# A change to a kernel

A Trainium2 kernel in raw Bass. Each change is traced through the code before it is run; then its result is given, and at the end why.

## The inputs

From the reference program:

~~~python
D_MODEL = 1024
BATCH = 1
SEQ = 512
DEPTH = 1
D_MIX = D_MODEL
D_A = D_MIX // 2
D_B = D_MIX - D_A
CHUNK = 128
H_A = 4
HD_A = D_A // H_A
H_B = 4
HD_B = D_B // H_B
CONV_W = 31
D_FF = 4 * D_MODEL
IN_COLS = 2 * D_A + 2 * D_B
EPS = 1e-6
HEAD_DIM = 64
DSA_HEADS = 8
DIFF_HEADS = 4
DIFF_DIM = 64
IDX_HEADS = 8
IDX_DIM = 64
TOPK_MAX = 256
D_FF_2 = 4 * D_MODEL
ROPE_THETA = 10000.0
Q_BLOCK = 128
NEG = -1e30
DSA_W = DSA_HEADS * HEAD_DIM
DIFF_W = DIFF_HEADS * 2 * DIFF_DIM
MIX_W = DSA_W + DIFF_W
IN_SIZES = (DSA_W, DSA_W, DSA_W,
            IDX_HEADS * IDX_DIM, IDX_DIM, IDX_HEADS,
            DIFF_W, DIFF_W, DIFF_W)
IN_COLS_2 = int(sum(IN_SIZES))
SPLIT_POINTS = tuple(int(v) for v in np.cumsum(IN_SIZES)[:-1])
f32 = jnp.float32
_drawn_inputs = setup_inputs
def setup_inputs(seed=0):
    out = dict(first_inputs(seed))
    for name, value in second_inputs(seed + 1).items():
        if name != "x":
            out[name + "_2"] = value
    return out
def setup_inputs(seed=0):
    import zlib
    import numpy as np
    out = dict(_drawn_inputs(seed))
    spreads = {}
    factors = {'sgu_ln_g': 9.54,
     'sgu_ln_b': 23.607,
     'conv_ln_b': 3.391,
     'g_post_mix_2': 3.989,
     'g_pre_mlp_2': 12.617,
     'g_post_mlp_2': 45.136,
     'g_diff_sub_2': 12.129,
     'lambda_q1_2': 43.528,
     'lambda_k1_2': 200.0,
     'lambda_q2_2': 2.781,
     'sgu_b': 3.059}
    for name, (base, spread) in spreads.items():
        noise = np.random.default_rng([zlib.crc32(name.encode()), seed]).standard_normal(out[name].shape)
        drawn = base * np.exp(spread * noise) if base else spread * noise
        out[name] = __import__('jax').numpy.asarray(drawn.astype(out[name].dtype))
    for name, factor in factors.items():
        out[name] = (out[name] * factor).astype(out[name].dtype)
    return out
~~~

## The kernel

This version passes the check below. Parts that the changes do not touch are left out, as marked.

~~~python
from contextlib import ExitStack
import math
import numpy as np
import concourse.bass as bass
from concourse import mybir
F32 = mybir.dt.float32
F32R = mybir.dt.float32r
ALU = mybir.AluOpType
ACT = mybir.ActivationFunctionType
P = 128
D = 1024
S = 512
KT = D // P
TB = S // P
FF = 4 * D
FT = FF // P
FH = FT // 2
TAPS = 31
PAD = TAPS - 1
POOL_TAPS = 10
# ... lines 21 to 24 left out
EPS = 1e-6
NEG = -1e30
TAKEN = -3e38
LAM_INIT = 0.8 - 0.6 * math.exp(0.0)
IDX_SCALE = (8 ** -0.5) * (64 ** -0.5)
# ... lines 30 to 36 stand in the diff
C_OUT1 = C_U + 4
C_FF1 = C_OUT1 + 8
C_IDXK = C_FF1 + 4 * FH
# ... lines 40 to 46 left out
C_FF2 = C_OUT2 + 8
CHUNKS = C_FF2 + 4 * FH
E_V, E_U, E_OUT1 = 8, 12, 16
E_FF1 = E_OUT1 + 16
# ... lines 51 to 55 left out
E_FF2 = E_OUT2 + 16
# ... lines 57 to 63 left out
PIECES = {20: 2, 21: 2, 24: 2, 27: 2, 30: 2, 31: 2, 32: 2}
# ... lines 65 to 75 left out
def pieces_at(n):
    if n < min(PIECES):
        return range(0)
    first = sum(PIECES.get(m, 3) for m in range(min(PIECES), n))
# ... lines 80 to 88 left out
    return n + 1 if n < DIFF_TILES else DIFF_TILES + 2 * (n - DIFF_TILES + 1)
def turns_of(n):
    return range(1 if n < DIFF_TILES else 2)
# ... lines 92 to 98 stand in the diff
NCOLS = _at
ROW_BS, ROW_LAM = 0, S
NROWS = S + 4 * HD
def build(nc, a):
    ctx = ExitStack()
    with ctx:
        place = [nc.sbuf_base + (-nc.sbuf_base) % 64]
        def size(shape):
            return 4 * int(np.prod(shape[1:]))
        def at(name, shape, dt, offset):
            return nc.alloc_sbuf_tensor_at(name, shape, dt, offset=offset)
        def sb(name, shape, dt=F32):
            offset = place[0]
            place[0] += size(shape) + (-size(shape)) % 32
            return at(name, shape, dt, offset)
# ... lines 114 to 120 stand in the diff
        wl = [sb(f"wl{i}", [P, 1024], F32R) for i in range(SLOTS)]
        uh_at = place[0]
        uh = sb("uh", [P, FH, S], F32R)
        ul_at = place[0]
        ul = sb("ul", [P, FH, S], F32R)
        ident = sb("ident", [P, P])
# ... lines 127 to 129 left out
        inv = sb("inv", [P, 2])
        eps = sb("eps", [P, TB])
        cols = sb("cols", [P, NCOLS])
        rb = sb("rb", [P, S])
# ... lines 134 to 139 stand in the diff
        tmp = [sb(f"tmp{i}", [P, S]) for i in range(4)]
        tmb = [sb(f"tmb{i}", [P, S]) for i in range(4)]
        ss2 = tmp[2]
        rb2 = ss
# ... lines 144 to 152 left out
        behind = place[0]
# ... lines 154 to 168 left out
        qa = at("qa", [P, 4, S], F32, uh_at + 24576)
        va = at("va", [P, TB, 512], F32, ul_at)
        vd = at("vd", [P, TB, 512], F32, ul_at + 8192)
# ... lines 172 to 178 stand in the diff
        sinr = at("sinr", [P, S], F32, behind + 12288)
        probs5 = at("probs5", [P, S], F32, behind + 8192)
        probs6 = at("probs6", [P, S], F32, behind + 14336)
        probs = [probs4[:, i] for i in range(4)] + [probs5[:], probs6[:]]
        pT = [[tmp[3], vd[:, 0]], [tmb[2], vd[:, 1]]]
        turn_bank = [3, 0]
# ... lines 185 to 192 stand in the diff
        sq_bank = [bank[6], bank[3]]
# ... lines 194 to 202 stand in the diff
            sem("cols_loaded"), sem("rows_loaded"), sem("sguw_loaded"), sem("tables_loaded"))
        raw_loaded = [sem(f"raw_loaded{i}") for i in range(SLOTS)]
        high_ready, split_ready, chunk_done = sem("high_ready"), sem("split_ready"), sem("chunk_done")
        slot_open = sem("slot_open")
        half_high, half_split = sem("half_high"), sem("half_split")
        consts_ready, table_loaded, sguw_masked = sem("consts_ready"), sem("table_loaded"), sem("sguw_masked")
        sums_done, sd_ready, rn_ready, bc_done, bc_used = (
            sem("sums_done"), sem("sd_ready"), sem("rn_ready"), sem("bc_done"), sem("bc_used"))
        xh_ready, xl_ready, sq_ready, sq_added = sem("xh_ready"), sem("xl_ready"), sem("sq_ready"), sem("sq_added")
        xg_ready, x1_ready, part_done, conv_pool = sem("xg_ready"), sem("x1_ready"), sem("part_done"), sem("conv_pool")
        x1_kept, tap_ready, first_even_done = sem("x1_kept"), sem("tap_ready"), sem("first_even_done")
        evacuated, down_out = sem("evacuated"), sem("down_out")
        dve_chain = sem("dve_chain")
# ... lines 216 to 222 left out
        mixa_high, mixa_low, mixb_high, mixb_low = (
            sem("mixa_high"), sem("mixa_low"), sem("mixb_high"), sem("mixb_low"))
        square_ready, uh_ready, ul_ready = sem("square_ready"), sem("uh_ready"), sem("ul_ready")
        natural_done, even_out_done = sem("natural_done"), sem("even_out_done")
        gain_ready, second_mean, lam_dots, x3_ready = (
            sem("gain_ready"), sem("second_mean"), sem("lam_dots"), sem("x3_ready"))
        tables_scaled, rope_step, rope_ready = sem("tables_scaled"), sem("rope_step"), sem("rope_ready")
        rope_moved = [sem("rope_moved_even"), sem("rope_moved_odd")]
        ki_ready, ki_moved, wi_transposed, wnat_ready = (
            sem("ki_ready"), sem("ki_moved"), sem("wi_transposed"), sem("wnat_ready"))
        logit_done, relu_out, score_step, top_step = (
            sem("logit_done"), sem("relu_out"), sem("score_step"), sem("top_step"))
        scores_done, shifted, exp_done, probs_ready, turned, pT_ready, pv_done, o_kept = (
# ... lines 236 to 246 stand in the diff
        @block.sync
        def _(sp):
            stream = a["wstream"]
            for k in range(KT):
                if k == 0:
                    sp.dma_start(raw[0][:, 0:512], stream[0][:, 0:512]).then_inc(half_loaded, 16)
                sp.dma_start(x[:, k], a["xT"][k]).then_inc(x_loaded[k], 16)
                if k == 3:
                    sp.dma_start(raw[0][:, 512:], stream[0][:, 512:]).then_inc(raw_loaded[0], 16)
                if k == 4:
                    sp.dma_start(raw[1][:], stream[1]).then_inc(raw_loaded[1], 16)
            for c in (2, 3):
                sp.dma_start(raw[c][:], stream[c]).then_inc(raw_loaded[c], 16)
# ... lines 260 to 268 left out
            def move_rope(g, dst, m):
                sp.wait_ge(rope_ready, g + 1)
                if g == 7:
                    sp.wait_ge(logit_done, 24)
# ... lines 273 to 281 left out
                if n in MOVES_AFTER:
                    g = MOVES_AFTER[n]
                    move_rope(g, (qa, ka)[g % 2], (g - 6) // 2)
# ... lines 285 to 305 stand in the diff
            nc.gpsimd.memset(mask[:], 0.0).then_inc(consts_ready, 1)
            nc.gpsimd.memset(center[:], -1.0 / P).then_inc(consts_ready, 1)
            pool.wait_ge(consts_ready, 3)
# ... lines 309 to 315 left out
            nc.gpsimd.memset(inv[:, 0:1], 1.0 / D).then_inc(consts_ready, 1)
            nc.gpsimd.memset(inv[:, 1:2], 1.0 / P).then_inc(consts_ready, 1)
# ... lines 318 to 416 left out
            for n in range(second_round * SLOTS, second_round * SLOTS + SLOTS):
                split_chunk(n)
                if n == C_FF2 + 3:
                    x4_squares()
# ... lines 421 to 433 stand in the diff
            def three(out, wh_, wl_, mh, ml, start, stop):
                mm(out, wh_, mh, start=start, stop=False)
                mm(out, wh_, ml, start=False, stop=False)
                return mm(out, wl_, mh, start=False, stop=stop)
            def chunk_transposed(s, out, mh, ml, operand=None, tiles0=0, start=True, stop=True, hooks={},
                                 tokens=slice(0, S)):
                for k in range(8):
                    if operand is not None:
                        pe.wait_ge(operand[0], operand[1] + k + 1)
                    ks = slice(k * P, k * P + P)
                    last = three(out, wh[s][:, ks], wl[s][:, ks], mh[:, tiles0 + k, tokens], ml[:, tiles0 + k, tokens],
                                 start and k == 0, stop and k == 7)
                    if k in hooks:
                        hooks[k]()
                last.then_inc(chunk_done, 1)
            def group_natural(n0, b0, before, between=()):
                for j in range(4):
                    s = (n0 + j) % SLOTS
                    pe.wait_ge(split_ready, n0 + j + 1)
                    for t in range(TB):
                        out = bank[(b0 + t) % 4][:]
                        ts = slice(t * P, t * P + P)
                        if j == 0:
                            pe.wait_ge(evacuated, before + t + 1)
                        for kk in range(2):
                            k = 2 * j + kk
                            ws = slice(kk * 512, kk * 512 + 512)
# ... lines 461 to 468 left out
            def several(n0, banks, tiles0, between=None, evacuated_before=None, lag=0):
                for turn in range(8 + lag * (len(banks) - 1)):
                    for c, b in enumerate(banks):
# ... lines 472 to 475 left out
                        ks = slice(k * P, k * P + P)
# ... lines 477 to 496 left out
            def norm_sums(i, src, which, ready, count, src2=None):
                if i >= 1:
                    pe.wait_ge(bc_used, i)
                pe.wait_ge(ready, count)
                for t in range(TB):
                    last = mm(NB[:, t:t + 1], src[:, t * P:t * P + P], inv[:, which:which + 1],
                              start=True, stop=True)
                if src2 is not None:
                    for t in range(TB):
                        last = mm(NB[:, 4 + t:5 + t], src2[:, t * P:t * P + P], inv[:, which:which + 1],
                                  start=True, stop=True)
                last.then_inc(sums_done, 1)
            def head_sums(h):
                at = 4 * (h % 2)
# ... lines 511 to 536 left out
            def norm_spread(i):
                pe.wait_ge(rn_ready, i + 1)
                r = rn1[:] if i == 6 else rn[:, 4:8] if i in (9, 11) else rn[:, 0:4]
                spread(NB, r).then_inc(bc_done, 1)
# ... lines 541 to 589 left out
            def out1_first(o):
# ... lines 591 to 597 left out
                for k in range(4):
                    pe.wait_ge(mixa_high, k + 1)
                    ws = slice(k * 256 + o % 2 * P, k * 256 + o % 2 * P + P)
                    mm(bank[o % 4][:], wh[n % SLOTS][:, ws], uh[:, k], start=k == 0, stop=False)
                    mm(bank[o % 4][:], wl[n % SLOTS][:, ws], uh[:, k], start=False, stop=False)
                for k in range(4):
                    pe.wait_ge(mixa_low, k + 1)
                    ws = slice(k * 256 + o % 2 * P, k * 256 + o % 2 * P + P)
                    last = mm(bank[o % 4][:], wh[n % SLOTS][:, ws], ul[:, k], start=False, stop=k == 3)
                last.then_inc(chunk_done if o % 2 else first_even_done, 1)
            def out1_heads(o, ks):
                for k in ks:
# ... lines 610 to 615 left out
                    ws = slice(i * P, i * P + P)
# ... lines 617 to 622 left out
            def out1_last(o):
                n = C_OUT1 + 7
                if o == 0:
                    pe.wait_ge(split_ready, n + 1)
                    pe.wait_ge(mixb_low, 4)
                if o == 3:
                    pe.wait_ge(evacuated, E_OUT1 + 2 * KT)
                if o >= 4:
                    pe.wait_ge(xl_ready, KT + o - 3)
                ws = slice(o * P, o * P + P)
                last = three(bank[X1_BANKS[o % 4]][:], wh[n % SLOTS][:, ws], wl[n % SLOTS][:, ws], uh[:, 7], ul[:, 7],
                             True, True)
                last.then_inc(chunk_done if o == 7 else part_done, 1)
# ... lines 636 to 653 left out
            norm_spread(4)
            for o in range(4, 8):
# ... lines 656 to 679 stand in the diff
                            chunk_transposed((up0 + c) % SLOTS, bank[c][:], xh, xl)
                    dn0 = up0 + FH
# ... lines 682 to 701 stand in the diff
                    pe.wait_ge(down_out, 16)
                else:
# ... lines 704 to 761 left out
            def turn(n):
# ... lines 763 to 800 left out
            def out2_part(o, k, slot, out):
                pe.wait_ge(xl_ready, 3 * KT + (k + 4) % 8 + 1)
                ws = slice(k % 4 * 256 + o % 2 * P, k % 4 * 256 + o % 2 * P + P)
# ... lines 804 to 819 left out
            def project_part(c, k0, k1):
# ... lines 821 to 824 left out
                for k in range(k0, k1):
                    ks = slice(k * P, k * P + P)
# ... lines 827 to 853 left out
            def out2(m, ks):
# ... lines 855 to 860 left out
                for o in (2 * m, 2 * m + 1):
# ... lines 862 to 865 left out
                    if ks[-1] == 3:
                        last.then_inc(chunk_done if o % 2 else even_out_done, 1)
# ... lines 868 to 872 left out
            out2(3, range(4))
            pe.wait_ge(evacuated, E_OUT2 + 8 + 5)
# ... lines 875 to 936 stand in the diff
            act.dma_start(cols[:, 0:8], a["cols"][:, 0:8]).then_inc(gain1_loaded, 16)
            act.dma_start(cols[:, 8:], a["cols"][:, 8:]).then_inc(cols_loaded, 16)
            act.wait_ge(consts_ready, 11)
            A(soft[:, 0:1], eps[:, 0:1], ACT.Sqrt).then_inc(table_loaded, 1)
            def norm_sd(i):
                act.wait_ge(sums_done, i + 1 if i < 7 else i)
                A(sd[:, 0:TB], NB[:, 0:TB], ACT.Sqrt, bias=eps[:, 0:1]).then_inc(sd_ready, 1)
            def norm_sd_last(i):
                act.wait_ge(sums_done, i)
                A(sd[:, 0:TB], NB[:].rearrange("p (a b) -> p a b", a=TB)[:, :, 0], ACT.Sqrt).then_inc(sd_ready, 1)
            def norm_rb(i, out):
                act.wait_ge(bc_done, i + 1)
                A(out[:], NB[:], ACT.Copy).then_inc(bc_used, 1)
            squares = [0]
            def square(src, scale=1.0):
                i = squares[0]
                if i >= 2:
                    act.wait_ge(sq_added, i - 1)
                A(sq[i % 2][:], src, ACT.Square, scale=scale).then_inc(sq_ready, 1)
                squares[0] += 1
# ... lines 957 to 1046 left out
            def hidden(e0, u0):
                for h in range(2):
                    with act.Fori(0, FH // 4) as r:
                        for c in range(4):
                            act.wait_ge(evacuated, r * 4 + (e0 + h * FH + c + 1))
                            if u0 or h:
                                act.wait_ge(ul_ready, r * 4 + (u0 + h * FH + c - 3))
                            A(tmb[c][:], tmp[c][:], ACT.Square).then_inc(square_ready, 1)
                            A(uh[:, bass.ds(r * 4 + c, 1), :].rearrange("p a n -> p (a n)"), tmp[c][:], ACT.Square
                              ).then_inc(uh_ready, 1)
# ... lines 1057 to 1115 left out
            def exp(n):
                diff, h, tb = tile_of(n)
                N = (tb + 1) * P
                for e in range(2):
# ... lines 1120 to 1122 left out
                    A(probs[slot][:, 0:N], probs[slot][:, 0:N], ACT.Exp, scale=-1.0, bias=soft[:, slot:slot + 1],
                      accum_out=total).then_inc(exp_done, 1)
# ... lines 1125 to 1190 left out
            def keep_x4(k):
                act.wait_ge(xl_ready, 4 * KT + k + 1)
                A(x[:, k], x4_bank[k % 3][:], ACT.Copy).then_inc(x4_kept, 1)
            for k in range(KT):
                act.wait_ge(x4_ready, k + 1)
                A(xh[:, k], x4_bank[k % 3][:], ACT.Copy, scale=col("pre_mlp", k)).then_inc(xh_ready, 1)
                if k:
                    keep_x4(k - 1)
                    act.wait_ge(x4_kept, k)
                    square(x[:, k - 1])
            keep_x4(KT - 1)
            act.wait_ge(x4_kept, KT)
# ... lines 1203 to 1234 stand in the diff
            chain = [0]
            def link(ins):
                chain[0] += 1
                ins.then_inc(dve_chain, 1)
                dve.wait_ge(dve_chain, chain[0])
            def mul(out, p, q):
                return V.tensor_tensor(out, p, q, ALU.mult)
            squares = [0]
            lows = [0]
            def add_square(acc, first, out=None):
                i = squares[0]
                dve.wait_ge(sq_ready, i + 1)
                if first:
                    V.tensor_copy(acc[:], sq[i % 2][:]).then_inc(sq_added, 1)
                else:
                    dve.wait_ge(sq_added, i)
                    V.tensor_tensor((acc if out is None else out)[:], acc[:], sq[i % 2][:], ALU.add).then_inc(sq_added, 1)
                squares[0] += 1
# ... lines 1253 to 1297 left out
            def conv(taps):
                for i in range(steps[0], steps[0] + taps):
                    j, t = DVE_TAPS[i]
                    first = t - (POOL_TAPS if j == 3 else 0)
# ... lines 1302 to 1305 left out
                    acc = conv_acc[i % 2][:]
# ... lines 1307 to 1311 left out
                        ins = V.tensor_scalar(acc, src, w, col("conv_b", j), ALU.mult, ALU.add)
# ... lines 1313 to 1383 left out
            def out1_last(k):
                if k == 7:
                    dve.wait_ge(chunk_done, C_OUT1 + 8)
                else:
                    dve.wait_ge(part_done, 6 + k + 1)
                if k == 0:
                    dve.wait_ge(evacuated, E_OUT1 + 2 * KT)
                out = x1_bank[k % 4][:]
                V.tensor_tensor(out, out, x[:, k], ALU.add).then_inc(x1_ready, 1)
# ... lines 1393 to 1475 left out
            def x1_square(k):
                i = squares[0]
                dve.wait_ge(sq_ready, i + 1)
                if k == 0:
                    V.tensor_copy(NB[:], sq[i % 2][:]).then_inc(sq_added, 1)
                else:
                    dve.wait_ge(sq_added, i)
                    V.tensor_tensor(NB[:] if k < KT - 1 else ss[:], sq[i % 2][:], NB[:], ALU.add).then_inc(sq_added, 1)
# ... lines 1484 to 1486 left out
            for k in range(KT):
                if k < KT - 2:
                    out1_last(k + 2)
                x1_low(k)
# ... lines 1491 to 1523 stand in the diff
            dve.wait_ge(gain_ready, 1)
            for k in range(KT):
                down_tile(k, C_FF1 + 3 * FH, x, 8)
                low_part(k, x[:, k], fgp[:, k:k + 1])
                if k == 0:
                    dve.wait_ge(uh_ready, 2 * FH)
# ... lines 1530 to 1553 left out
            b0 = bank[0]
# ... lines 1555 to 1563 left out
            def rope_first(g, n, first):
# ... lines 1565 to 1569 left out
                cs = rope_tokens(g)
                mul(tmp[0][:, cs], first[:, cs], cosr[:, cs]).then_inc(rope_step, 1)
                mul(tmb[3][:, cs], first[:, cs], sinr[:, cs]).then_inc(evacuated, 1)
            def rope_second(g, n, second):
                dve.wait_ge(chunk_done, n + 2)
                cs = rope_tokens(g)
                mul(tmp[1][:, cs], second[:, cs], sinr[:, cs]).then_inc(rope_step, 1)
                mul(tmp[2][:, cs], second[:, cs], cosr[:, cs]).then_inc(evacuated, 1)
            def rope_join(g, out0):
# ... lines 1579 to 1581 left out
                cs = rope_tokens(g)
# ... lines 1583 to 1776 left out
                    x4_scale(k + 2)
            squares[0] += KT
# ... lines 1779 to 1838 stand in the diff
    f = {k: np.asarray(v) for k, v in inputs.items()}
    f32 = np.float32
    def columns(v):
        return np.reshape(v, (-1, P)).T
    def tiles(w, n):
        k, m = w.shape
        return w.reshape(k // P, P, m // n, n).transpose(2, 1, 0, 3).reshape(m // n, P, -1)
    def natural(w):
        return w.reshape(4, 2, P, 512).transpose(0, 2, 1, 3).reshape(4, P, 1024)
    def halves(w):
# ... lines 1849 to 1856 stand in the diff
    glu = np.stack([tiles(val, P), tiles(gate, P)], axis=1).reshape(8, P, 1024)
    w2 = f["w_in_2"][0]
    at = np.cumsum([0, 512, 512, 512, 512, 64, 8, 512, 512, 512])
    q_a, k_a, v_a, q_i, k_i, w_i, q_d, k_d, v_d = (w2[:, at[i]:at[i + 1]] for i in range(9))
    idxk = np.concatenate([k_i, w_i, np.zeros((D, P - 72), f32)], axis=1)
# ... lines 1862 to 1875 stand in the diff
    freq = (f32(1.0) / np.power(f32(10000.0), np.arange(0, HD, 2, dtype=f32) / f32(HD))).astype(f32)
    angle = (np.arange(S, dtype=f32)[:, None] * freq[None, :]).T
    arrays = {
        "xT": f["x"][0].T.reshape(KT, P, S),
# ... lines 1880 to 1885 stand in the diff
    }
    arrays = {n: np.ascontiguousarray(v) for n, v in arrays.items()}
    assert arrays["wstream"].shape[0] == CHUNKS and arrays["cols"].shape == (P, NCOLS)
# ... lines 1889 to 1895 stand in the diff
~~~

## The check

Each version is built for the chip and then run in the instruction-level simulator with its race detector on. The run must end, and the outputs must be finite and agree with the reference within bounds. A version can fail by a data race, a semaphore race, a deadlock, NaN or inf, wrong values, a read of memory that it has not written, or a refusal by the build. The simulator fills memory that was never written with NaN and refuses most reads of bytes that still belong to an earlier tile.

## Change 1, to the kernel above

~~~diff
--- before.py
+++ after.py
@@ -30,7 +30,6 @@
 ATT_SCALE = 64 ** -0.5
 SLOTS = 4
 WARM_MIDDLE = 3
-POOL_TILES = 2
 C_GLU = 0
 C_V = C_GLU + 8
 C_U = C_V + 4
@@ -92,7 +91,7 @@
 COLS = {}
 _at = 0
 for _name, _n in (("norm1", 8), ("norm2", 8), ("final", 8), ("pre_mix", 8), ("post_mix", 8),
-                  ("pre_mlp", 8), ("post_mlp", 8), ("conv_b", 4), ("conv_g", 4), ("conv_lb", 4),
+                  ("pre_mlp", 8), ("conv_b", 4), ("conv_g", 4), ("conv_lb", 4),
                   ("diff_g", 1), ("sgu_g", 4), ("sgu_lb", 4), ("conv_w", 4 * TAPS)):
     COLS[_name] = _at
     _at += _n
@@ -114,7 +113,9 @@
         def sem(name):
             return ctx.enter_context(nc.semaphore(name))
         x = sb("x", [P, KT, S])
+        xh_at = place[0]
         xh = sb("xh", [P, KT, S], F32R)
+        xl_at = place[0]
         xl = sb("xl", [P, KT, S], F32R)
         raw = [sb(f"raw{i}", [P, 1024]) for i in range(SLOTS)]
         wh = [sb(f"wh{i}", [P, 1024], F32R) for i in range(SLOTS)]
@@ -134,6 +135,9 @@
         ss = sb("ss", [P, S])
         sq = [sb(f"sq{i}", [P, S]) for i in range(2)]
         sd = sb("sd", [P, 8])
+        row_squares = sb("row_squares", [P, 8])
+        row_bias = sb("row_bias", [P, TB])
+        row_factor = sb("row_factor", [P, 8])
         rn = sb("rn", [P, 8])
         rn1 = sb("rn1", [P, TB])
         fgp = sb("fgp", [P, KT])
@@ -172,7 +176,11 @@
         ropey = at("ropey", [P, 2, 2, S], F32, ul_at + 16384)
         probs4 = at("probs4", [P, 4, S], F32, ul_at + 24576)
         ym = at("ym", [P, KT, S], F32, uh_at + 8192)
-        y = at("y", [P, KT, S], F32, behind)
+        y0 = at("y0", [P, TB, 512], F32, behind)
+        post = at("post", [P, D], F32, behind + 8192)
+        x4b = at("x4b", [P, 4, TB, KT, 32], F32, xh_at)
+        x4r = at("x4r", [P, TB, KT, 4, 32], F32, xl_at)
+        x4rows = at("x4rows", [P, TB, D], F32, xl_at)
         work = at("work", [P, TB, S], F32, behind)
         ki = at("ki", [P, S], F32, behind + 8192)
         cosr = at("cosr", [P, S], F32, behind + 10240)
@@ -185,8 +193,6 @@
         relus = [sq[0], sq[1], tmb[2], tmp[3]]
         kept = [tmb[0], tmb[1], rb, vd[:, 2]]
         assert behind + 16384 <= nc.sbuf_usable_end, (behind + 16384, nc.sbuf_usable_end)
-        H = S // 2
-        token_half = [slice(0, H), slice(H, S)]
         bank = [ctx.enter_context(nc.psum_tensor(f"bank{i}", [P, S], F32)) for i in range(8)]
         NB = bank[7]
         xg_bank = [bank[4], bank[5]]
@@ -194,9 +200,6 @@
         conv_acc = [bank[5], bank[6]]
         x1_bank = [bank[i] for i in X1_BANKS]
         x4_bank = [bank[4], bank[5], bank[6]]
-        last_bank = [bank[5], bank[6]]
-        half_bank = [bank[7], bank[3]]
-        product_bank = [bank[0], bank[1], bank[4]]
         x_loaded = [sem(f"x_loaded{k}") for k in range(KT)]
         half_loaded, gain1_loaded = sem("half_loaded"), sem("gain1_loaded")
         cols_loaded, rows_loaded, sguw_loaded, tables_loaded = (
@@ -236,11 +239,14 @@
             sem("scores_done"), sem("shifted"), sem("exp_done"), sem("probs_ready"), sem("turned"),
             sem("pT_ready"), sem("pv_done"), sem("o_kept"))
         lam_exp, eps_scaled = sem("lam_exp"), sem("eps_scaled")
-        ym_gained, y_scaled, y_gained, x4_ready, x4_kept = (
-            sem("ym_gained"), sem("y_scaled"), sem("y_gained"), sem("x4_ready"), sem("x4_kept"))
-        scaled_result, result, pool_result, stored, last_spread = (
-            sem("scaled_result"), sem("result"), sem("pool_result"), sem("stored"), sem("last_spread"))
-        half_done, half_added, half_square = sem("half_done"), sem("half_added"), sem("half_square")
+        ym_gained, y_scaled, x4_ready, x4_kept = (
+            sem("ym_gained"), sem("y_scaled"), sem("x4_ready"), sem("x4_kept"))
+        post_loaded, x4_turned, x4_moved, rows_done = (
+            sem("post_loaded"), sem("x4_turned"), sem("x4_moved"), sem("rows_done"))
+        first_squares, first_bias, first_gained, last_squares, last_root, last_factor, last_gained, first_scaled = (
+            sem("first_squares"), sem("first_bias"), sem("first_gained"), sem("last_squares"), sem("last_root"),
+            sem("last_factor"), sem("last_gained"), sem("first_scaled"))
+        result, pool_result, stored = sem("result"), sem("pool_result"), sem("stored")
         def col(name, k, n=1):
             return cols[:, COLS[name] + k:COLS[name] + k + n]
         block = ctx.enter_context(nc.Block())
@@ -285,21 +291,18 @@
             load_rounds(moving + 3, CHUNKS // SLOTS)
             for n in range(CHUNKS // SLOTS * SLOTS, CHUNKS):
                 load(n)
-            vector_tiles = KT - POOL_TILES
-            def store(k, i):
-                cs = token_half[i]
-                sp.dma_start(a["out"][k][:, cs], x[:, k, cs]).then_inc(stored, 16)
-            for k in range(KT):
-                sp.wait_ge(result, k + 1)
-                store(k, 0)
-            for k in range(vector_tiles):
-                sp.wait_ge(result, KT + k + 1)
-                store(k, 1)
-                if k % 3 == 2:
-                    j = k // 3
-                    sp.wait_ge(pool_result, 2 * j + 2)
-                    store(vector_tiles + j, 1)
-            sp.wait_ge(stored, 16 * 2 * KT)
+            def store(t, d):
+                ds = slice(512 * d, 512 * d + 512)
+                sp.dma_start(a["out"][t][:, ds], x4rows[:, t, ds]).then_inc(stored, 16)
+            for t in range(TB):
+                sp.wait_ge(result, t + 1)
+                store(t, 1)
+                if t:
+                    sp.wait_ge(pool_result, t)
+                    store(t - 1, 0)
+            sp.wait_ge(result, TB + 1)
+            store(TB - 1, 0)
+            sp.wait_ge(stored, 16 * 2 * TB)
         @block.gpsimd
         def _(pool):
             nc.gpsimd.memset(ident[:], 0.0).then_inc(consts_ready, 1)
@@ -421,13 +424,10 @@
             split_rounds(second_round + 1, CHUNKS // SLOTS)
             for n in range(CHUNKS // SLOTS * SLOTS, CHUNKS):
                 split_chunk(n)
-            pool.wait_ge(bc_used, 15)
-            for j in range(POOL_TILES):
-                k = KT - POOL_TILES + j
-                cs = token_half[1]
-                nc.gpsimd.tensor_tensor(y[:, k, cs], y[:, k, cs], rb[:, cs], ALU.mult).then_inc(pool_result, 1)
-                pool.wait_ge(pool_result, 2 * j + 1)
-                nc.gpsimd.tensor_tensor(x[:, k, cs], x[:, k, cs], y[:, k, cs], ALU.add).then_inc(pool_result, 1)
+            for t in range(TB - 1):
+                pool.wait_ge(first_scaled, t + 1)
+                nc.gpsimd.tensor_tensor(x4rows[:, t, 0:512], x4rows[:, t, 0:512], y0[:, t], ALU.add
+                                        ).then_inc(pool_result, 1)
         @block.tensor
         def _(pe):
             mm = nc.tensor.matmul
@@ -656,24 +656,21 @@
                 out1_heads(o, range(3))
             for o in range(4):
                 out1_last(o)
-            def feed_forward(c0, e0, down0, xl0, ul0, i, squares, together, between=None):
+            def feed_first(c0, e0, xl0, i, squares, together, between=None):
+                several(c0, range(together), xl0, between, evacuated_before=e0 - 4)
+                sums_at, spread_at = (0, 2) if i == 5 else (2, 4)
+                norms = {sums_at: lambda: norm_sums(i, ss, 0, sq_added, squares),
+                         spread_at: lambda: norm_spread(i)}
+                for c in range(together, 4):
+                    pe.wait_ge(split_ready, c0 + c + 1)
+                    pe.wait_ge(evacuated, e0 + c - 3)
+                    if c == 3 and i == 5:
+                        pe.wait_ge(xl_ready, xl0 + KT)
+                    chunk_transposed((c0 + c) % SLOTS, bank[c][:], xh, xl, hooks=norms if c == together else {})
+            def feed_forward(c0, e0, ul0):
                 for h in range(2):
                     up0 = c0 + 2 * FH * h
-                    first = 0
-                    if h == 0:
-                        first = 1
-                        several(up0, range(together), xl0, between, evacuated_before=e0 - 4)
-                        sums_at, spread_at = (0, 2) if i == 5 else (2, 4)
-                        norms = {sums_at: lambda: norm_sums(i, ss, 0, sq_added, squares),
-                                 spread_at: lambda: norm_spread(i)}
-                        for c in range(together, 4):
-                            pe.wait_ge(split_ready, up0 + c + 1)
-                            pe.wait_ge(evacuated, e0 + c - 3)
-                            if c == 3 and i == 5:
-                                pe.wait_ge(xl_ready, xl0 + KT)
-                            chunk_transposed((up0 + c) % SLOTS, bank[c][:], xh, xl,
-                                             hooks=norms if c == together else {})
-                    with pe.Fori(first, FH // 4) as r:
+                    with pe.Fori(1 - h, FH // 4) as r:
                         for c in range(4):
                             pe.wait_ge(split_ready, r * 4 + (up0 + c + 1))
                             pe.wait_ge(evacuated, r * 4 + (e0 + h * FH + c - 3))
@@ -682,20 +679,21 @@
                     for c in range(4):
                         o, kk = divmod(c, 2)
                         pe.wait_ge(split_ready, dn0 + c + 1)
-                        if kk == 0 and down0 + 8 * h:
-                            pe.wait_ge(down_out, down0 + 8 * h + o - 1)
+                        if kk == 0 and h:
+                            pe.wait_ge(down_out, 8 * h + o - 1)
                         chunk_transposed((dn0 + c) % SLOTS, bank[4 + o][:], uh, ul, tiles0=8 * kk,
                                          operand=(ul_ready, ul0 + h * FH + 8 * kk) if o == 0 else None,
                                          start=kk == 0, stop=kk == 1)
-                    with pe.Fori(1, 3 if down0 and h else 4) as r:
+                    with pe.Fori(1, 4) as r:
                         for c in range(4):
                             o, kk = divmod(c, 2)
                             pe.wait_ge(split_ready, r * 4 + (dn0 + c + 1))
                             if kk == 0:
-                                pe.wait_ge(down_out, r * 2 + (down0 + 8 * h + o - 1))
+                                pe.wait_ge(down_out, r * 2 + (8 * h + o - 1))
                             chunk_transposed((dn0 + c) % SLOTS, bank[4 + o][:], uh, ul, tiles0=8 * kk,
                                              start=kk == 0, stop=kk == 1)
-            feed_forward(C_FF1, E_FF1, 0, KT, 0, 5, 2 * KT, 3, lambda turn: out1_last(4 + turn) if turn < 4 else None)
+            feed_first(C_FF1, E_FF1, KT, 5, 2 * KT, 3, lambda turn: out1_last(4 + turn) if turn < 4 else None)
+            feed_forward(C_FF1, E_FF1, 0)
             def project(n, u, operand=None, hooks={}, tokens=slice(0, S)):
                 pe.wait_ge(split_ready, n + 1)
                 if n == C_QI + 3:
@@ -875,62 +873,43 @@
             norm_sums_last(12, 5 * KT)
             norm_spread(12)
             keep_warm(WARM_MIDDLE)
-            feed_forward(C_FF2, E_FF2, 16, 4 * KT, 2 * FH, 13, 6 * KT, 3)
-            def half_sums_first(i):
-                if i == 0:
-                    pe.wait_ge(bc_used, 14)
-                    pe.wait_ge(sq_added, 7 * KT - 1)
-                mm(half_bank[i][:, 0:H], ident[:], eps[:, 0:1].to_broadcast([P, H]), start=True, stop=False)
-                for t in range(2):
-                    b = 2 * i + t
-                    mm(half_bank[i][:, t * P:t * P + P], ss[:, b * P:b * P + P], inv[:, 0:1].to_broadcast([P, P]),
-                       start=False, stop=False)
-            def half_sums_last(i):
-                pe.wait_ge(half_square, i + 1)
-                for t in range(2):
-                    b = 2 * i + t
-                    last = mm(half_bank[i][:, t * P:t * P + P], sq[1][:, b * P:b * P + P],
-                              inv[:, 0:1].to_broadcast([P, P]), start=False, stop=t == 1)
-                last.then_inc(sums_done, 1)
-            def half_spread(out, i):
-                for t in range(2):
-                    factor = rn[:, 2 * i + t:2 * i + t + 1].to_broadcast([P, P])
-                    last = nc.tensor.transpose(out[:, t * P:t * P + P], factor, ident[:])
-                return last
-            dn0 = CHUNKS - 4
-            for c in range(2):
-                pe.wait_ge(split_ready, dn0 + c + 1)
-                if c == 0:
-                    pe.wait_ge(down_out, 16 + 8 + 5)
-                chunk_transposed((dn0 + c) % SLOTS, bank[4][:], uh, ul, tiles0=8 * c, start=c == 0, stop=c == 1)
-            for i in range(2):
-                cs = token_half[i]
-                for c in range(2):
-                    n = dn0 + 2 + c
-                    if i == 0:
-                        pe.wait_ge(split_ready, n + 1)
-                        if c == 0:
-                            pe.wait_ge(down_out, 16 + 8 + 6)
-                    for k in range(8):
-                        ks = slice(k * P, k * P + P)
-                        last = three(last_bank[i][:, 0:H], wh[n % SLOTS][:, ks], wl[n % SLOTS][:, ks],
-                                     uh[:, 8 * c + k, cs], ul[:, 8 * c + k, cs], c == 0 and k == 0, c == 1 and k == 7)
-                        if k == 7 and i == 1:
-                            last.then_inc(chunk_done, 1)
-                        if k == 7 and c == 1 and i == 0:
-                            last.then_inc(half_done, 1)
-                        if i == 1 and c == 0 and k == 0:
-                            half_sums_first(0)
-                        if i == 1 and c == 0 and k == 3:
-                            half_sums_last(0)
-                        if i == 1 and c == 0 and k == 6:
-                            pe.wait_ge(rn_ready, 15)
-                            half_spread(half_bank[0], 0).then_inc(bc_done, 1)
-            half_sums_first(1)
-            half_sums_last(1)
-            pe.wait_ge(rn_ready, 16)
-            half_spread(half_bank[1], 1).then_inc(bc_done, 1)
-            half_spread(bank[2], 1).then_inc(last_spread, 1)
+            def rows_group(n0, h, d):
+                for j in range(8):
+                    n = n0 + j
+                    s = n % SLOTS
+                    pe.wait_ge(split_ready, n + 1)
+                    for t in range(TB):
+                        ts = slice(t * P, t * P + P)
+                        out = bank[t if d else 4 + t][:]
+                        if j == 0 and h == 0 and d == 0 and t == 0:
+                            pe.wait_ge(x4_kept, KT)
+                            pe.wait_ge(bc_used, 14)
+                        if j == 0 and h != d:
+                            pe.wait_ge(evacuated, E_FF2 + h * FH + FH - 3 + t)
+                        for kk in range(2):
+                            f = 2 * j + kk
+                            ws = slice(kk * 512, kk * 512 + 512)
+                            if d == 0 and t == 0:
+                                pe.wait_ge(ul_ready, 2 * FH + h * FH + f + 1)
+                            mm(out, uh[:, f, ts], wh[s][:, ws], start=f == 0 and not (d == 1 and h == 1), stop=False)
+                            mm(out, uh[:, f, ts], wl[s][:, ws], start=False, stop=False)
+                            last = mm(out, ul[:, f, ts], wh[s][:, ws], start=False, stop=f == 15 and (h == 1 or d == 0))
+                        if j == 7 and t < 3 and (h or not d):
+                            last.then_inc(rows_done, 1)
+                    last.then_inc(chunk_done, 1)
+            for h in range(2):
+                up0 = C_FF2 + 2 * FH * h
+                if h == 0:
+                    feed_first(C_FF2, E_FF2, 4 * KT, 13, 6 * KT, 3)
+                else:
+                    pe.wait_ge(down_out, 16 + TB)
+                with pe.Fori(1 - h, FH // 4) as r:
+                    for c in range(4):
+                        pe.wait_ge(split_ready, r * 4 + (up0 + c + 1))
+                        pe.wait_ge(evacuated, r * 4 + (E_FF2 + h * FH + c - 3))
+                        chunk_transposed((up0 + c) % SLOTS, bank[4 * h + c][:], xh, xl)
+                for d in range(2):
+                    rows_group(up0 + FH + 8 * d, h, d)
         @block.scalar
         def _(act):
             A = nc.scalar.activation
@@ -1203,32 +1182,36 @@
             square(x[:, KT - 1])
             norm_sd(13)
             norm_rb(13, rb)
+            act.dma_start(post[:], a["post"].partition_broadcast(P)).then_inc(post_loaded, 16)
             hidden(E_FF2, 2 * FH)
-            for k in range(KT - 1):
-                act.wait_ge(down_out, 24 + k + 1)
-                square(y[:, k])
-                A(y[:, k], y[:, k], ACT.Copy, scale=col("post_mlp", k)).then_inc(y_gained, 1)
-            def half_sq(i):
-                cs = token_half[i]
-                act.wait_ge(half_added, i + 1)
-                if i == 0:
-                    act.wait_ge(sq_added, 7 * KT - 2)
-                A(sq[1][:, cs], y[:, KT - 1, cs], ACT.Square).then_inc(half_square, 1)
-            def half_sd(i):
-                act.wait_ge(sums_done, 14 + i)
-                A(sd[:, 2 * i:2 * i + 2], half_bank[i][:, 0:H].rearrange("p (a b) -> p a b", a=2)[:, :, 0], ACT.Sqrt
-                  ).then_inc(sd_ready, 1)
-            def half_gain(i):
-                cs = token_half[i]
-                A(y[:, KT - 1, cs], y[:, KT - 1, cs], ACT.Copy, scale=col("post_mlp", KT - 1)).then_inc(y_gained, 1)
-            half_sq(0)
-            half_gain(0)
-            half_sd(0)
-            half_sq(1)
-            half_sd(1)
-            half_gain(1)
-            act.wait_ge(last_spread, 1)
-            A(rb[:, H:], bank[2][:, 0:H], ACT.Copy).then_inc(bc_used, 1)
+            def move_x4(b, c):
+                act.dma_start(x4r[32 * c:32 * c + 32, :, :, b], x4b[32 * b:32 * b + 32, c]
+                              ).then_inc(x4_moved, 16)
+            act.wait_ge(x4_turned, KT)
+            for i in range(16):
+                act.wait_ge(chunk_done, C_FF2 + 3 * FH + i // 2 + 1)
+                move_x4(i // 4, i % 4)
+            for t in range(TB):
+                act.wait_ge(down_out, 16 + TB + t + 1)
+                A(tmp[t][:], y0[:, t], ACT.Square, accum_out=row_squares[:, t:t + 1]).then_inc(first_squares, 1)
+            def last_rows(t):
+                if t < 3:
+                    act.wait_ge(rows_done, 6 + t + 1)
+                else:
+                    act.wait_ge(chunk_done, CHUNKS)
+                A(tmb[t][:], bank[t][:], ACT.Square, accum_out=row_squares[:, 4 + t:5 + t]).then_inc(last_squares, 1)
+                act.wait_ge(last_squares, t + 1)
+                act.wait_ge(first_bias, 1)
+                A(sd[:, t:t + 1], row_squares[:, 4 + t:5 + t], ACT.Sqrt, scale=1.0 / D, bias=row_bias[:, t:t + 1]
+                  ).then_inc(last_root, 1)
+            def first_rows(t):
+                act.wait_ge(last_factor, t + 1)
+                act.wait_ge(first_gained, t + 1)
+                A(y0[:, t], y0[:, t], ACT.Copy, scale=row_factor[:, t:t + 1]).then_inc(first_scaled, 1)
+            last_rows(0)
+            for t in range(1, TB):
+                last_rows(t)
+                first_rows(t - 1)
         @block.vector
         def _(dve):
             V = nc.vector
@@ -1491,33 +1474,30 @@
                 x1_square(k)
             norm_factor(5)
             dve.wait_ge(bc_used, 6)
-            def hidden(h, e0, u0, up0):
+            def hidden(h, e0, u0, up0, b0=0):
                 with dve.Fori(0, FH // 4) as r:
                     for c in range(4):
                         dve.wait_ge(chunk_done, r * 4 + (up0 + c + 1))
                         if u0 or h:
                             dve.wait_ge(uh_ready, r * 4 + (u0 + h * FH + c - 3))
-                        V.scalar_tensor_tensor(out=tmp[c][:], in0=bank[c][:], scalar=0.0, in1=rb[:], op0=ALU.max,
+                        V.scalar_tensor_tensor(out=tmp[c][:], in0=bank[b0 + c][:], scalar=0.0, in1=rb[:], op0=ALU.max,
                                                op1=ALU.mult).then_inc(evacuated, 1)
                         dve.wait_ge(uh_ready, r * 4 + (u0 + h * FH + c + 1))
                         V.tensor_tensor(ul[:, bass.ds(r * 4 + c, 1), :].rearrange("p a n -> p (a n)"), tmb[c][:],
                                         uh[:, bass.ds(r * 4 + c, 1), :].rearrange("p a n -> p (a n)").bitcast(F32),
                                         ALU.subtract).then_inc(ul_ready, 1)
-            def down_loop(dn0, acc, add):
+            def down_loop(dn0, acc):
                 with dve.Fori(0, 4) as r:
                     for o in range(2):
                         dve.wait_ge(chunk_done, r * 4 + (dn0 + 2 * o + 2))
                         dst = acc[:, bass.ds(r * 2 + o, 1), :].rearrange("p a n -> p (a n)")
-                        if add:
-                            V.tensor_tensor(dst, bank[4 + o][:], dst, ALU.add).then_inc(down_out, 1)
-                        else:
-                            V.tensor_copy(dst, bank[4 + o][:]).then_inc(down_out, 1)
+                        V.tensor_tensor(dst, bank[4 + o][:], dst, ALU.add).then_inc(down_out, 1)
             def down_tile(k, dn0, acc, done0):
                 dve.wait_ge(chunk_done, dn0 + 2 * k + 2)
                 dve.wait_ge(down_out, done0)
                 V.tensor_tensor(acc[:, k], bank[4 + k % 2][:], acc[:, k], ALU.add).then_inc(down_out, 1)
             hidden(0, E_FF1, 0, C_FF1)
-            down_loop(C_FF1 + FH, x, True)
+            down_loop(C_FF1 + FH, x)
             hidden(1, E_FF1, 0, C_FF1 + 2 * FH)
             link(V.tensor_scalar(diff_gain[:], col("diff_g", 0), 1.0 - LAM_INIT, None, ALU.mult))
             mul(fgp[:], col("final", 0, 8), col("pre_mix", 0, 8)).then_inc(gain_ready, 1)
@@ -1779,60 +1759,39 @@
             norm_factor(13)
             dve.wait_ge(bc_used, 14)
             hidden(0, E_FF2, 2 * FH, C_FF2)
-            down_loop(C_FF2 + FH, y, False)
-            hidden(1, E_FF2, 2 * FH, C_FF2 + 2 * FH)
-            for k in range(KT - 1):
-                down_tile(k, C_FF2 + 3 * FH, y, 24)
-                if k > 0:
-                    add_square(ss, k == 1)
-            add_square(ss, False)
-            def last_tile(i):
-                cs = token_half[i]
-                if i == 0:
-                    dve.wait_ge(half_done, 1)
-                else:
-                    dve.wait_ge(chunk_done, CHUNKS)
-                V.tensor_tensor(y[:, KT - 1, cs], last_bank[i][:, 0:H], y[:, KT - 1, cs], ALU.add).then_inc(half_added, 1)
-            def half_factor(i):
-                dve.wait_ge(sd_ready, 13 + i)
-                if i == 0:
-                    dve.wait_ge(bc_done, 14)
-                V.reciprocal(rn[:, 2 * i:2 * i + 2], sd[:, 2 * i:2 * i + 2]).then_inc(rn_ready, 1)
-            products = [0]
-            def scale_result(k, i):
-                cs = token_half[i]
-                n = products[0]
-                if n >= 3:
-                    dve.wait_ge(result, n - 2)
-                mul(product_bank[n % 3][:, 0:H], y[:, k, cs], half_bank[i][:, 0:H]).then_inc(scaled_result, 1)
-                products[0] += 1
-            results = [0]
-            def add_result(k, i):
-                cs = token_half[i]
-                n = results[0]
-                dve.wait_ge(scaled_result, n + 1)
-                V.tensor_tensor(x[:, k, cs], product_bank[n % 3][:, 0:H], x[:, k, cs], ALU.add).then_inc(result, 1)
-                results[0] += 1
-            last_tile(0)
-            half_factor(0)
-            dve.wait_ge(bc_done, 15)
-            dve.wait_ge(y_gained, KT)
-            scale_result(0, 0)
+            def rows_out(n0, done0, t):
+                if t < 3:
+                    dve.wait_ge(rows_done, done0 + t + 1)
+                else:
+                    dve.wait_ge(chunk_done, n0 + 8)
+            for t in range(TB):
+                rows_out(C_FF2 + FH, 0, t)
+                V.tensor_copy(y0[:, t], bank[4 + t][:]).then_inc(down_out, 1)
+            hidden(1, E_FF2, 2 * FH, C_FF2 + 2 * FH, 4)
             for k in range(KT):
-                if k + 1 < KT:
-                    scale_result(k + 1, 0)
-                add_result(k, 0)
-                if k == 4:
-                    last_tile(1)
-                if k == 6:
-                    half_factor(1)
-            dve.wait_ge(bc_done, 16)
-            dve.wait_ge(y_gained, KT + 1)
-            scale_result(0, 1)
-            for k in range(KT - POOL_TILES):
-                if k + 1 < KT - POOL_TILES:
-                    scale_result(k + 1, 1)
-                add_result(k, 1)
+                V.transpose(x4b[:, :, :, k].rearrange("p c t j -> p t c j"),
+                            x[:, k].rearrange("p (t c j) -> p t c j", t=TB, c=4)).then_inc(x4_turned, 1)
+            for t in range(TB):
+                rows_out(C_FF2 + 3 * FH, 3, t)
+                dve.wait_ge(down_out, 16 + t + 1)
+                V.tensor_tensor(y0[:, t], bank[4 + t][:], y0[:, t], ALU.add).then_inc(down_out, 1)
+            dve.wait_ge(post_loaded, 16)
+            dve.wait_ge(first_squares, TB)
+            V.tensor_scalar(row_bias[:], row_squares[:, 0:TB], 1.0 / D, EPS, ALU.mult, ALU.add).then_inc(first_bias, 1)
+            for t in range(TB):
+                mul(y0[:, t], y0[:, t], post[:, 0:512]).then_inc(first_gained, 1)
+            dve.wait_ge(x4_moved, 16 * 16)
+            for t in range(TB):
+                dve.wait_ge(last_squares, t + 1)
+                mul(bank[t][:], bank[t][:], post[:, 512:]).then_inc(last_gained, 1)
+                dve.wait_ge(last_root, t + 1)
+                V.reciprocal(row_factor[:, t:t + 1], sd[:, t:t + 1]).then_inc(last_factor, 1)
+                dve.wait_ge(last_gained, t + 1)
+                dve.wait_ge(last_factor, t + 1)
+                V.scalar_tensor_tensor(out=x4rows[:, t, 512:], in0=bank[t][:], scalar=row_factor[:, t:t + 1],
+                                       in1=x4rows[:, t, 512:], op0=ALU.mult, op1=ALU.add).then_inc(result, 1)
+            V.scalar_tensor_tensor(out=x4rows[:, 3, 0:512], in0=y0[:, 3], scalar=row_factor[:, 3:4],
+                                   in1=x4rows[:, 3, 0:512], op0=ALU.mult, op1=ALU.add).then_inc(result, 1)
 def kernel(**inputs):
     import concourse.bacc as bacc
     from concourse.bass_utils import run_bass_kernel_spmd
@@ -1849,8 +1808,10 @@
         return w.reshape(D, 2, 4, 2, 32).transpose(0, 1, 3, 2, 4).reshape(D, 512)
     def down(w):
         return w.reshape(2, 2, 8, P, 8, P).transpose(0, 4, 1, 3, 2, 5).reshape(2, 16, P, 1024)
-    def feed_forward(w_up, w_down):
-        up, dn = tiles(w_up, P).reshape(2, FH, P, 1024), down(w_down)
+    def down_rows(w):
+        return w.reshape(2, 8, 2, P, 2, 512).transpose(0, 4, 1, 3, 2, 5).reshape(2, 16, P, 1024)
+    def feed_forward(w_up, w_down, lay):
+        up, dn = tiles(w_up, P).reshape(2, FH, P, 1024), lay(w_down)
         return [up[0], dn[0], up[1], dn[1]]
     w_in, w_out = f["w_in"][0], f["w_out"][0]
     u, v, val, gate = (w_in[:, 512 * i:512 * i + 512] for i in range(4))
@@ -1862,14 +1823,14 @@
     parts = [glu, natural(v), tiles(u, P), tiles(w_out[:512], 256),
              w_out[512:896].reshape(3, P, 8, P).transpose(2, 0, 1, 3).reshape(3, 8, P, P).transpose(0, 2, 1, 3).reshape(3, P, -1),
              w_out[896:].reshape(1, P, -1),
-             *feed_forward(f["w_ff1"][0], f["w_ff2"][0]),
+             *feed_forward(f["w_ff1"][0], f["w_ff2"][0], down),
              tiles(idxk, P), tiles(halves(q_i), P), tiles(halves(q_d), P), tiles(halves(k_d), P), natural(v_d),
              natural(v_a),
              *(tiles(halves(w), P)[2 * m:2 * m + 2] for m in range(2) for w in (q_a, k_a)),
              tiles(f["w_out_2"][0][512:], 256), tiles(f["w_out_2"][0][:512], 256),
-             *feed_forward(f["w_up_2"][0], f["w_down_2"][0])]
+             *feed_forward(f["w_up_2"][0], f["w_down_2"][0], down_rows)]
     cols = [f["norm1_g"], f["norm2_g"], f["final_g"], f["g_pre_mix_2"], f["g_post_mix_2"], f["g_pre_mlp_2"],
-            f["g_post_mlp_2"], f["conv_b"], f["conv_ln_g"], f["conv_ln_b"], f["g_diff_sub_2"], f["sgu_ln_g"], f["sgu_ln_b"]]
+            f["conv_b"], f["conv_ln_g"], f["conv_ln_b"], f["g_diff_sub_2"], f["sgu_ln_g"], f["sgu_ln_b"]]
     taps = f["conv_w"][0].reshape(TAPS, 4, P).transpose(2, 1, 0).reshape(P, 4 * TAPS)
     rows = [f["sgu_b"], f["lambda_q1_2"], f["lambda_k1_2"], f["lambda_q2_2"],
             f["lambda_k2_2"]]
@@ -1880,6 +1841,7 @@
         "wstream": np.concatenate(parts, axis=0),
         "cols": np.concatenate([columns(c) for c in cols] + [taps], axis=1),
         "rows": np.concatenate([r.reshape(-1) for r in rows]),
+        "post": f["g_post_mlp_2"].reshape(-1),
         "sguw": f["sgu_w"][0].transpose(2, 0, 1),
         "cos": np.tile(np.cos(angle), (4, 1)),
         "sin": np.tile(np.sin(angle), (4, 1)),
@@ -1889,7 +1851,7 @@
     nc = bacc.Bacc("TRN2", target_bir_lowering=False, num_devices=1)
     a = {n: nc.dram_tensor(n, v.shape, mybir.dt.from_np(v.dtype), kind="ExternalInput").ap()
          for n, v in arrays.items()}
-    a["out"] = nc.dram_tensor("out", (KT, P, S), F32, kind="ExternalOutput").ap()
+    a["out"] = nc.dram_tensor("out", (TB, P, D), F32, kind="ExternalOutput").ap()
     build(nc, a)
     r = run_bass_kernel_spmd(nc, [arrays], core_ids=[0])
-    return np.ascontiguousarray(np.asarray(r.results[0]["out"]).reshape(D, S).T).reshape(1, S, D)
+    return np.ascontiguousarray(np.asarray(r.results[0]["out"])).reshape(1, S, D)
~~~

### Trace

1. Hunks in order.
 - Constants: `POOL_TILES` goes; `post_mlp` leaves `COLS`.
 - Allocation: `xh_at`, `xl_at`, `row_squares`, `row_bias`, `row_factor`; `y` becomes `y0` and `post` in `behind`; `x4b` lies over xh, `x4r`/`x4rows` over xl.
 - Bank lists and half-token names go; semaphores are swapped.
 - Sync: eight stores by token tile. Pool: three adds.
 - PE: `feed_first` split from `feed_forward`; the second down product is now token-major in `rows_group`.
 - ACT: `post` load, 16 `move_x4` DMAs, row squares, roots and scaling.
 - DVE: `hidden` gains `b0`; then copies, transposes and the final scaling.
 - Host: `down_rows`, `post`, output `(TB, P, D)`.

2. Space. The three new tiles take 32 + 32 + 32 bytes. `cols` falls from 201 columns (804, padded 832) to 193 (772, padded 800). Net growth is 64 bytes; left-out allocations prevent a total. `y0` takes behind+0..8192 and `post` 8192..12288, inside the asserted 16384. `x4b` is 4·4·8·32·4 = 16384 bytes, exactly xh; `x4r` and `x4rows` exactly cover xl. Semaphores grow by six.

3. FF1 after the split. The old call had `down0` 0, so its loops were `Fori(1, 4)`, as now. `Fori(1 - h, 4)` gives 1 then 0, as `first` did. At h=1 the wait is `8 * h + o - 1` = 7, 8, unchanged. `feed_first` for i=13 keeps sums at k=2 and spread at k=4. Equivalent.

4. Do the second-half banks collide? h=0 up uses banks 0..3. `rows_group` d=0 writes 4..7 after `x4_kept >= 8` and `bc_used >= 14`; these cover ACT's reads of banks 4..6 and NB, and each `keep_x4` first waits for `xl_ready`, covering DVE's reads. d=1 writes banks 0..3 after `evacuated >= E_FF2 + 13 + t`: chunk 12+t sat in bank t and is evacuation 13+t. Match. h=1 up uses 4..7 after `down_out >= 20`: 16 from FF1 plus DVE's four copies. h=1 d=0 waits for `E_FF2 + 29 + t`, the evacuation of chunk 12+t of the second half. All ordered.

5. Does the partial sum in banks 0..3 survive? At h=0, d=1, f=0 sets `start`, and no instruction stops it. At h=1, d=1 `start` is False for f=0. Between them PE writes only 4..7 and DVE `hidden(1, ..., 4)` reads 4..7. The Trainium skill's PSUM page says a matmul without the first flag adds where the bit is set; the earlier matmuls set every column. The sum carries.

6. Are `uh`/`ul` overwritten early? DVE's first h=1 evacuation needs `chunk_done` of an h=1 up chunk, which follows all h=0 `rows_group` matmuls in PE order; ACT waits on that evacuation. The skill's TensorE page gives matmul start and completion in program order. Operand waits are `2*FH + h*FH + f + 1`: 33..48, then 49..64, following FF1's 32. Closed.

7. Counts. `rows_done` rises three for (0,0), none for (0,1), three for (1,0), three for (1,1): 1..3, 4..6, 7..9. DVE uses bases 0 and 3, ACT base 6. Tile 3 uses `chunk_done`: n0+8, and CHUNKS for the last. Each group increments `chunk_done` eight times; 2·(16+16) = 64 chunks equals 4·FH. At j=7 tile t<3 has its final matmul, so reading bank 4+t while PE writes the next bank is clean.

8. Weight layout. `down_rows` yields h, d, j, P, kk, 512; row tile h·16+2j+kk is `f`. `uh[:, f, ts]` is stationary [128 features, 128 tokens], `wh[:, ws]` moving 512 columns: one full bank. All three split products are present.

9. Transposition. The 32-block transpose gives `x4b[32b+j, c, t, k, i]` = x[32b+i, k, 128t+32c+j]. `move_x4` puts it at `x4r[32c+j, t, k, b, i]`: token 128t+32c+j, feature 128k+32b+i. That is `x4rows` order. The AP has partition plus three free dims and 512 elements, 16 blocks. Both DMA sides are [32, 4, 8, 32], with partitions on dim 0 only.

10. Is xh or xl still being read? DVE passes `hidden(1)` only after the last up chunk's `chunk_done`, before writing `x4b`. ACT waits `x4_turned >= 8` and `chunk_done >= C_FF2 + 3*FH + 1`, beyond every up matmul, before writing xl. DVE's read of x follows `bc_used >= 14`, which ACT signals after waiting for `x4_kept >= KT`. Closed by those waits.

11. Does the `post` load land on live `ki`, `probs5` or `cosr` bytes? ACT issues it after `norm_rb(13)`, which waits for a spread PE makes from DVE's factor of x4, downstream of the attention. The printed chain orders it; left-out lines may alias more there. DVE waits `post_loaded >= 16` before reading.

12. Do ACT and DVE block each other? ACT: 16 moves, last after `C_FF2 + 3*FH + 8`; then squares on `down_out` 21..24. DVE: transposes, adds, then `first_squares >= 4`, bias, four gains, `x4_moved >= 256` (16·16), then `last_squares`. ACT `last_rows(0)` posts the square before waiting for `first_bias`, which DVE issued earlier. `first_rows(t-1)` needs `last_factor >= t`, which needs only `last_rows(t-1)`. No cycle, and PE's last group waits on neither.

13. Final tiles. DVE scales bank t after `last_squares >= t+1`, so ACT's read is over. Each DVE instruction has one PSUM tensor. `y0[:, 3]` is written by the fourth gain and read by the last instruction with no `first_gained >= 4` wait. Could it be stale? Many later DVE instructions and waits on them stand between, including `last_gained >= 4` and `last_factor >= 4`; the skill's Vector page says one intervening op removes the hazard, and the queue is in order. It closes that way rather than by its own count.

14. Pool and stores. Pool adds tile t after `first_scaled >= t+1`, which follows `last_factor`, issued behind `x4_moved >= 256`; so its `x4rows` bytes are landed. Stores: `result` 1..4, `pool_result` 1..3, `result` 5; total 16·8 = 128, matching the wait.

15. Values. Bias is sum0/D + EPS; the root adds sum1/D; the reciprocal and gain reproduce the norm, and x4 is added once. The host output is already token-major.

16. Weighing. No fault emerges. The riskiest new access is the DMA write into xl, closed by `act.wait_ge(chunk_done, C_FF2 + 3 * FH + i // 2 + 1)`; remaining doubt is the last `y0[:, 3]` read and the strided transpose operand. The forecast is a pass.

Verdict before the run: it passes the check (chance of passing: 82 in 100).

### Result

The version read memory that it had not written, or went out of bounds.

~~~text
RuntimeError: Attempt to read data for sbuf tensor x4rows_125 (id: 82) accessed memory that's potentially conflicting with
  - x4r_124 (line 108, 
~~~

## Trying a fix

The message names a read of `x4rows_125` (id 82) that conflicts with another tensor, `x4r_124`, allocated at line 108; the rest is cut. Change 1 allocates two tensors at `xl_at`: `x4r`, 4·8·4·32 = 4096 floats per partition, and `x4rows`, 4·1024 = 4096. The 16 `move_x4` DMAs write only under the name `x4r`, so the bytes then belong to it. Every first reader, the DVE `in1=x4rows[:, t, 512:]` and `in1=x4rows[:, 3, 0:512]` and the Pool add, names `x4rows`, which nothing has written. The waits are not at fault: `x4_moved` reaches 256 first. The repair must give writer and readers one allocation. Writing through a rearranged view of `x4rows` does so and leaves all later uses alone. `x4b` is written and read under one name, and so are `y0` and `post`.

~~~diff
--- before.py
+++ after.py
@@ -180,5 +180,4 @@
         post = at("post", [P, D], F32, behind + 8192)
         x4b = at("x4b", [P, 4, TB, KT, 32], F32, xh_at)
-        x4r = at("x4r", [P, TB, KT, 4, 32], F32, xl_at)
         x4rows = at("x4rows", [P, TB, D], F32, xl_at)
         work = at("work", [P, TB, S], F32, behind)
@@ -1186,5 +1185,6 @@
             hidden(E_FF2, 2 * FH)
             def move_x4(b, c):
-                act.dma_start(x4r[32 * c:32 * c + 32, :, :, b], x4b[32 * b:32 * b + 32, c]
+                x4r = x4rows[32 * c:32 * c + 32, :, :].rearrange("p t (k b i) -> p t k b i", k=KT, b=4)
+                act.dma_start(x4r[:, :, :, b, :], x4b[32 * b:32 * b + 32, c]
                               ).then_inc(x4_moved, 16)
             act.wait_ge(x4_turned, KT)
~~~

The view addresses float 1024t + 128k + 32b + i, exactly what `x4r` addressed, and the 16 moves together write all 4096 floats of all 128 partitions. The reads therefore find bytes of their own tensor. No count, wait or space changes. The new risk is the slicing of a rearranged view, a form that `norm_sd_last` already uses. A later fault may have been hidden, most likely at the final `y0[:, 3]` read or in the values; neither recount shows one. Chance of passing: 85 in 100.

The patched version passed the check.

The run confirms that the refusal goes once the moves write through a view of `x4rows`; no fault behind it showed. The patched version was not run on a chip. Addresses, instructions and waits are the same as before, so the patch quiets the check rather than changing what the program does. It gives up no overlap and no part of the change. Defining `x4rows` once as a view of `x4r` would be another place.

## Why change 1 failed

The deciding rule comes from the stated check: most reads through one tensor of bytes that still belong to another are refused, even at the same address and after every wait. Before the change the output came from `x` and `y`, each written and read under its own name, so no late read crossed from one tensor to another.

On a chip the bytes would be the intended ones: `dve.wait_ge(x4_moved, 16 * 16)` waits for all 16 moves, and the skill's DMA page says the full increment means the data landed. Only the checker objects.

The trace in hindsight. Step 9's "That is `x4rows` order" is true of the layout, but the step stopped there, as if equal bytes were enough. Step 14's "so its `x4rows` bytes are landed" is likewise true, but it is an ordering argument. Neither asked under which name the bytes were written. Step 2 had noted that both names "exactly cover xl" and drew nothing from it; a search for writes to `x4rows` would have found them only in Vector and Pool instructions that themselves read those bytes first.

Step 16's "No fault emerges" and its forecast of a pass were false: it placed the risk on the DMA write into xl, when it was the read behind it.

Step 13 closed the `y0[:, 3]` read with many intervening Vector instructions; the skill's page measured one intervening op removing staleness, which supports that reading on the chip. The patched version keeps that code and passed the simulator's race detector.

Step 12 puts the last move after `C_FF2 + 3*FH + 8`; with i = 15, `i // 2 + 1` is 8, so that count is right.

To carry over. Where a change lays two tensor names over the same bytes, find for each name the write made under that name before its first read; matching addresses and semaphores do not satisfy this simulator, whereas a rearranged view of one tensor, used for the write or for the read, does.
